# A change to a kernel

A Trainium2 kernel in raw Bass. Each change is traced through the code before it is run; then its result is given, and at the end why.

## The inputs

From the reference program:

~~~python
D_MODEL = 1024
BATCH = 1
SEQ = 1024
DEPTH = 2
N_META = 16
CONV_CH = 512
CONV_K = 31
ATT_HEADS = 8
HEAD_DIM = 64
ATT_WIDTH = ATT_HEADS * HEAD_DIM
IDX_HEADS = 8
IDX_DIM = 64
TOPK_MAX = 256
Q_BLOCK = 128
ROPE_THETA = 10000.0
AB_SPLIT_WIDTHS = (CONV_CH, CONV_CH, ATT_WIDTH, ATT_WIDTH, ATT_WIDTH, IDX_HEADS * IDX_DIM, IDX_DIM, IDX_HEADS)
RNN_WIDTH = 1280
RNN_BLOCKS = 10
RNN_BLOCK_W = RNN_WIDTH // RNN_BLOCKS
RNN_CONV_K = 4
RG_C = 8.0
N_GROUPS = 4
EXPERTS_PER_GROUP = 8
N_EXPERTS = N_GROUPS * EXPERTS_PER_GROUP
TOP_K_INNER = 2
D_EXPERT = 512
EXPERT_BLOCK = 128
LN_EPS = 1e-5
DN_ALPHA = (2 * DEPTH) ** 0.25
DN_BETA = (8 * DEPTH) ** -0.25
N_EVEN = (DEPTH + 1) // 2
N_ODD = DEPTH // 2
kernel_name = 'hybrid_conv_dsa_rglru_hmoe'
~~~

The reference program's inputs, by name, type and shape:

~~~text
x: float32 [1, 1024, 1024]
meta_tokens: float32 [16, 1024]
ab_w_in: float32 [1, 1024, 3144]
ab_conv_w: float32 [1, 31, 512]
ab_conv_b: float32 [1, 512]
ab_ln_g: float32 [1, 512]
ab_ln_b: float32 [1, 512]
ab_w_out: float32 [1, 1024, 1024]
c_w_in: float32 [1, 1024, 2560]
c_conv_w: float32 [1, 4, 1280]
c_conv_b: float32 [1, 1280]
c_gate_a_w: float32 [1, 10, 128, 128]
c_gate_a_b: float32 [1, 1280]
c_gate_x_w: float32 [1, 10, 128, 128]
c_gate_x_b: float32 [1, 1280]
c_lambda: float32 [1, 1280]
c_w_out: float32 [1, 1280, 1024]
moe_router_group_w: float32 [2, 1024, 4]
moe_router_group_b: float32 [2, 4]
moe_router_expert_w: float32 [2, 1024, 32]
moe_router_expert_b: float32 [2, 32]
moe_w_gate: float32 [2, 32, 1024, 512]
moe_w_up: float32 [2, 32, 1024, 512]
moe_w_down: float32 [2, 32, 512, 1024]
ln_mix_g: float32 [2, 1024]
ln_mix_b: float32 [2, 1024]
ln_ffn_g: float32 [2, 1024]
ln_ffn_b: float32 [2, 1024]
~~~

## The kernel

This version passes the check below. Parts that the changes do not touch are left out, as marked.

~~~python
from contextlib import ExitStack
import numpy as np
import concourse.bass as bass
from concourse import mybir
ALU = mybir.AluOpType
ACT = mybir.ActivationFunctionType
F32 = mybir.dt.float32
F32R = mybir.dt.float32r
BF16 = mybir.dt.bfloat16
I32 = mybir.dt.int32
U32 = mybir.dt.uint32
X = mybir.AxisListType.X
P = 128
# ... lines 14 to 16 left out
SEQ = 1024
T = META + SEQ
# ... lines 19 to 22 left out
CT = CONV_CH // P
# ... lines 24 to 28 left out
NG, EPG, NE = 4, 8, 32
# ... lines 30 to 32 left out
UNIT = P // 2
MAXU = (2 * T + NE * (UNIT - 1)) // UNIT
MAXC = -(-MAXU // 2)
# ... lines 36 to 48 left out
PH = 8
NPH = T // PH
SHIFTS = -(-(CONV_K + PH - 1) // PH)
CG = CONV_CH * PH // P
# ... lines 53 to 57 left out
C_ROW = C_IB + MAXC
# ... lines 59 to 63 left out
UNUSED = 4096
# ... lines 65 to 78 left out
    def __init__(self, eng, sem, base=0):
        self.eng, self.sem, self.base, self.n = eng, sem, base, 0
    def link(self, ins):
        self.n += 1
        ins.then_inc(self.sem, 1)
        self.eng.wait_ge(self.sem, self.base + self.n)
# ... lines 85 to 101 left out
    def sb(self, name, shape, dtype=F32, side=None):
        return self.stack.enter_context(self.nc.sbuf_tensor(name, shape, dtype, side=side))
    def ps(self, name, shape):
        return self.stack.enter_context(self.nc.psum_tensor(name, shape, F32))
    def sem(self, name):
        self.sems.append(self.nc.alloc_semaphore(name))
        return self.sems[-1]
# ... lines 109 to 112 left out
def project_pairs(nc, name, hT_hi, hT_lo, w_d, pair0, loops, act_step, step, last_step, steps, store, extra,
                  weights, beside, beside_act, prefetch, behind_act, behind_pool):
    with Ctx(nc) as c:
# ... lines 116 to 124 left out
        used, stored, finished = (c.sem(name + n) for n in ("_used", "_stored", "_finished"))
# ... lines 126 to 129 left out
        def _(sp):
            def load(p):
                for s in range(2):
                    sp.wait_ge(lo_done[s], p)
                    sp.dma_start(raw[:, s, :], w_d[bass.ds(p + pair0, 1), :, s, :].rearrange("a p n -> (a p) n")
                                 ).then_inc(w_loaded[s], 16)
            def store_pair(p):
                sp.wait_ge(used, p + 2)
                store(sp, tmp, p, stored)
            for s in range(2):
                sp.sem_inc(w_loaded[s], 16)
            sp.sem_inc(stored, STORE_INC)
# ... lines 142 to 151 left out
            sp.wait_ge(stored, STORE_INC * (n_stored + 1))
        @block.scalar
        def _(act):
# ... lines 155 to 162 left out
            for s in range(2):
                act.sem_inc(taken[s], 1)
                act.sem_inc(hi_done[s], 1)
            beside_act(act, 0)
            for kind, (a, b) in enumerate(loops):
# ... lines 168 to 176 left out
        def lows_and_steps(eng):
# ... lines 178 to 181 left out
            def work(kind, p, steps0):
# ... lines 183 to 187 left out
                if kind == 0:
                    eng.wait_ge(stored, p * STORE_INC + STORE_INC)
# ... lines 190 to 192 left out
            eng.sem_inc(used, 1)
            for s in range(2):
                eng.sem_inc(lo_done[s], 1)
            base = 0
            split_lo(1, 0)
            for kind, (a, b) in enumerate(loops):
# ... lines 199 to 229 left out
    first, last = min(-(-a // PH) * PH, b), b // PH * PH
    return [(i, j) for i, j in ((a, first), (first, last), (last, b)) if j > i]
def rotary_pairs(nc, name, hT_hi, hT_lo, w_pairs_d, pair0, loops, cs, rot_d, rot0, glu=None, **kw):
    def extra(c):
        return {"u": c.sb(name + "_u", [P, 2, TP]), "ro": c.sb(name + "_ro", [P, 2, TP])}
    def store(eng, t, r, stored):
        for h4 in range(4):
            eng.dma_start(rot_d[bass.ds(r + rot0, 1), h4, :, :, :].rearrange("a h p n -> (a p) h n"),
                          t["ro"][32 * h4:32 * h4 + 32, :, :]).then_inc(stored, 16)
# ... lines 239 to 254 left out
    def last_step(eng, gates, ps, p):
        tile = glu_tile(glu, p - loops[0][1])
        for j in range(3):
            for a, b in phase_runs(j * TC, min((j + 1) * TC, T)):
                r, n = a % PH, a // PH
                rows = min(PH, b - a)
                by_phase = lambda x: x.rearrange("p (n r) -> p r n", r=rows)
                last = eng.tensor_tensor(tile[:, r:r + rows, n:n + (b - a) // rows], by_phase(gates[:, a:b]),
# ... lines 263 to 281 left out
def index_and_gates(nc, hT_d, hT_hi, hT_lo, w_d, cs, cos_d, sin_d, small, const, logits, rot_d, stage, score, qi, glu, weights, relu_out):
# ... lines 283 to 290 left out
    with Ctx(nc) as c:
# ... lines 292 to 300 left out
        h_hi_done, h_lo_done, w_hi_done, w_lo_done, tile_mm, taken, turned, stored, cs_loaded, small_loaded, zeroed, chain = (
            c.sem("qki_" + n) for n in ("h_hi", "h_lo", "w_hi", "w_lo", "mm", "taken", "turned", "stored", "cs", "small", "zeroed", "chain"))
# ... lines 303 to 313 left out
        def _(sp):
# ... lines 315 to 325 left out
            def store(i):
                sp.wait_ge(turned, i + 1)
                for h4 in range(4):
                    sp.dma_start(rot_d[ROT_QI + ORDER_P[i], h4, :, :, :].rearrange("h p n -> p h n"), ro[32 * h4:32 * h4 + 32, :, :]
                                 ).then_inc(stored, 16)
# ... lines 331 to 349 left out
            sp.wait_ge(stored, STORE_INC)
# ... lines 351 to 354 left out
            sp.wait_ge(stored, 2 * STORE_INC)
# ... lines 356 to 360 left out
            sp.wait_ge(stored, 3 * STORE_INC)
# ... lines 362 to 442 left out
        def _(dve):
# ... lines 444 to 451 left out
            def rotate(i):
                cos, sin = cs[:, 0, :], cs[:, 1, :]
                dve.wait_ge(taken, 2 * i + 2)
                if i:
                    dve.wait_ge(stored, STORE_INC * i)
# ... lines 457 to 506 left out
            for n, (b, h0, heads) in enumerate(SCORE_UNITS):
# ... lines 508 to 608 left out
class Keys:
    STEPS = 3
    BEFORE = 2
    def __init__(self, c):
        self.thr, self.cand, self.cnt, self.need = (c.sb(n, [P, 8], U32) for n in ("thr", "cand", "cnt", "need"))
    def in_psum(self, c):
        ps = c.ps("key_ps", [P, 512])
        self.most, self.keep, self.bit = ps[:, 0:8], ps[:, 8:16].bitcast(U32), ps[:, 16:24].bitcast(U32)
    def search(self, dve, step, counted, act_counted, score, junk):
        thr, cand, keep, bit = self.thr[:, 0:NPICK], self.cand[:, 0:NPICK], self.keep[:, 0:NPICK], self.bit[:, 0:1]
        cnt = lambda a, b: self.cnt[:, a:b].bitcast(F32)
        ours = [(n, b) for n, b in enumerate(PICKED) if b not in ON_ACT]
        ch = Chain(dve, step)
        for n, b in enumerate(PICKED):
# ... lines 623 to 626 left out
        for i in range(KEY_BITS):
# ... lines 628 to 631 left out
            for k, (n, b) in enumerate(ours):
# ... lines 633 to 805 left out
    at, norm_at, k = [None] * N, [], 0
# ... lines 807 to 820 left out
UNIT_OF = {n: u for u, ns in enumerate(UNITS) for n in ns}
# ... lines 822 to 825 left out
GROUP_IN = {n: g for g, n in enumerate(GROUP_ROUNDS, FIRST_GROUPS)}
# ... lines 827 to 831 left out
def first_loads(pre, rot_d, band_d, band_loaded, loaded):
    b_raw = pre[:, 0:BAND_RING * SHIFTS * P].rearrange("p (s n) -> p s n", s=BAND_RING)
    raw = pre[:, RAW_AT:].rearrange("p (s n) -> p s n", s=2)
    def load_head(sp, h):
        for j, row in enumerate((ROT_Q, ROT_K)):
# ... lines 837 to 841 left out
def attention_and_conv(nc, first, band_loaded, loaded, const, v, score, oT, glu4, cb, lnp, a_d, aT, ahead, w_out_d):
    at, norm_at = group_order()
    turned_before = [sum(len(key_groups(b)) for _, b in STEPS[:n]) for n in range(N + 1)]
    with Ctx(nc) as d:
# ... lines 846 to 855 left out
        mean, half = d.sb("conv_mean", [P, NPH]), d.sb("conv_half", [P, 2 * CG])
# ... lines 857 to 869 left out
        stored = [d.sem(f"conv_stored{t}") for t in range(CT)]
# ... lines 871 to 887 left out
        def groups(n, early):
            part = slice(0, EARLY_GROUPS) if early else slice(EARLY_GROUPS, None)
            return list(enumerate(key_groups(STEPS[n][1]), at[n]))[part]
# ... lines 891 to 894 left out
        def _(sp):
# ... lines 896 to 912 left out
            def store_tile(t):
                sp.wait_ge(swished, t + 1)
                for r in range(PH):
                    sp.dma_start(a_d[P * t:P * (t + 1), :, :].rearrange("(g c) r n -> c g r n", c=GC)[:, :, r, :],
                                 glu4[GC * r:GC * (r + 1), W4 * t:W4 * (t + 1), PAD:]).then_inc(stored[t], 16)
            def load_tile(t):
                sp.wait_ge(stored[t], 16 * PH)
# ... lines 920 to 928 left out
        def _(pool):
            def split(h, part):
                s, j = h % 2, part // 2
                hi, lo, rows = ((qs, qs, slice(64, P)), (k_hi, k_lo, slice(0, P)))[j]
# ... lines 933 to 938 left out
                else:
                    pool.wait_ge(hi_done, 2 * (h - 1) + j + 1)
                    pool.tensor_tensor(lo[rows, s, :], raw[rows, j, :], hi[rows, s, :].bitcast(F32), ALU.subtract
                                       ).then_inc(lo_done, 1)
                    pool.wait_ge(lo_done, 2 * h + j + 1)
            def line(g):
                pool.wait_ge(turned_on, g + 1)
                pool.tensor_scalar(group(g), group(g), half[:, g:g + 1], half[:, CG + g:CG + g + 1], ALU.mult, ALU.add
                                   ).then_inc(lined, 1)
            pool.tensor_scalar(half[:], lnp[:], 0.5, None, ALU.mult).then_inc(halved, 1)
# ... lines 949 to 1050 left out
        def _(act):
# ... lines 1052 to 1054 left out
            def beside(n):
# ... lines 1056 to 1070 left out
                if 0 <= t < CT:
# ... lines 1072 to 1075 left out
                    for i in range(W4):
                        g = W4 * t + i
                        act.activation(spare[:, t % 2, i, :], group(g), ACT.Tanh, bias=half[:, CG + g:CG + g + 1],
                                       scale=half[:, g:g + 1]).then_inc(turned_on, 1)
# ... lines 1080 to 1087 left out
            def p_high(n, early):
# ... lines 1089 to 1091 left out
                for k, js in groups(n, early):
                    act.wait_ge(t_mm, k + 1)
                    rows = key_rows(n)
                    src = t_ps[k % 2][0:rows, 0:len(js) * P].rearrange("p (j q) -> p j q", q=P)[:, :, 0:q]
                    act.activation(pT[0:rows, n % 2, js[0]:js[-1] + 1, 0, 0:q], src, ACT.Copy).then_inc(p_hi_done, 1)
# ... lines 1097 to 1126 left out
        def _(dve):
# ... lines 1128 to 1135 left out
            def p_low(n, early):
# ... lines 1137 to 1139 left out
                for k, js in groups(n, early):
                    dve.wait_ge(p_hi_done, turned_before[n] + k - at[n] + 1)
                    rows = key_rows(n)
                    src = t_ps[k % 2][0:rows, 0:len(js) * P].rearrange("p (j q) -> p j q", q=P)[:, :, 0:q]
                    two = pT[0:rows, n % 2, js[0]:js[-1] + 1, :, 0:q]
# ... lines 1145 to 1219 left out
def layer_norm_rows(dve, ch, x, add_rows, between, stat, gb, q, out, out_free, var_done, root_done, normed, n):
    for j, a in enumerate(HALVES):
# ... lines 1222 to 1236 left out
class Picks:
    def __init__(self, c):
        self.oh = c.sb("pick_o", [P, 2, NB, NE], side=RIGHT)
        self.both, self.run = (c.sb("pick_" + n, [P, NB, NE], BF16, side=RIGHT) for n in ("both", "run"))
# ... lines 1241 to 1244 left out
    def work(self, c, name):
        self.g8, self.e8 = c.sb(name + "_pg8", [P, 8]), c.sb(name + "_pe8", [P, 8])
        self.g_at, self.e_at = c.sb(name + "_pga", [P, 8], U32), c.sb(name + "_pea", [P, 8], U32)
# ... lines 1248 to 1272 left out
        last = pe.matmul(out, self.tri[:, 0, :], self.both[:, b, :], start=True, stop=b == first)
# ... lines 1274 to 1277 left out
        sel, at, at_i = work
# ... lines 1279 to 1309 left out
def mix_out(nc, name, const, srcs, w_d, resid_d, gb_d, wr_d, rb_d, h_d, sum_d, logits, picks, first, ahead, first_parts, scratch=None):
# ... lines 1311 to 1317 left out
    def first_piece(i):
        at = next(at for at, (_, _, ks, _) in enumerate(src_tiles) if starts[i] < ks.stop)
# ... lines 1320 to 1329 left out
    with Ctx(nc) as c:
        S, H, A = ahead.split, len(ahead.homes), len(ahead.raw)
# ... lines 1332 to 1345 left out
        place_work = (c.sb(name + "_sel", [P, 2, NB, NE]), c.sb(name + "_at", [P, 2, NB]), c.sb(name + "_ati", [P, 2, NB], I32))
        var_done, root_done = c.sem(name + "_vd"), c.sem(name + "_rtd")
        p_loaded = c.sem(name + "_pl")
        r_loaded, stored = ([c.sem(name + f"_{what}{s}") for s in range(2)] for what in ("rl", "sd"))
# ... lines 1350 to 1357 left out
        def _(sp):
# ... lines 1359 to 1366 left out
            for n, b in enumerate(blocks):
# ... lines 1368 to 1371 left out
        def _(pool):
            for n, b in enumerate(blocks):
                pool.wait_ge(normed, 2 * n + 2)
                for dst in (h_d, sum_d):
                    pool.dma_start(dst[tok0(b) - row0:tok0(b) - row0 + toks(b), :], h2[n % 2][0:toks(b), :]).then_inc(stored[n % 2], 16)
            for s in range(2):
                pool.wait_ge(stored[s], 32 * len(blocks[s::2]))
        @block.scalar
        def _(act):
# ... lines 1381 to 1399 left out
            for n, b in enumerate(blocks):
# ... lines 1401 to 1411 left out
        def _(dve):
# ... lines 1413 to 1441 left out
            for n, b in enumerate(blocks):
# ... lines 1443 to 1454 left out
                def out_free():
                    if n >= 2:
                        dve.wait_ge(stored[n % 2], 32 * (n // 2))
# ... lines 1458 to 1461 left out
                dve.sem_inc(res_used, 1)
# ... lines 1463 to 1470 left out
        def _(pe):
            def product(n, beside=None):
# ... lines 1473 to 1478 left out
                for i, (k, j) in enumerate(order):
# ... lines 1480 to 1499 left out
            def router(n):
                q = toks(blocks[n])
                if n:
                    pe.wait_ge(l_done, n)
                for k in range(KC):
                    if k % 4 == 0:
                        pe.wait_ge(t_taken, 2 * n + k // 4 + 1)
                    last = pe.matmul(l_ps[0:q, 0:NL], hT[:, k, 0:q], wr[:, k, :], start=(k == 0), stop=(k == KC - 1))
                last.then_inc(l_mm, 1)
            def rank(n):
                pe.wait_ge(chosen, n + 1)
                if n:
                    pe.wait_ge(rank_read, n)
                picks.count(pe, rank_ps[:, 0:NE], blocks[n], first).then_inc(rank_mm, 1)
            product(0)
            pe.wait_ge(p_loaded, 64)
            for n in range(N - 1):
                last = n == N - 2
                def beside(i):
                    if i == TURN_AT:
                        if n:
                            rank(n - 1)
                        if not last:
                            turn(n)
                product(n + 1, beside)
                if last:
                    turn(n)
                router(n)
            turn(N - 1)
            router(N - 1)
EXPERT_CHUNK, EXPERT_CHUNKS = 2048, 6
BEFORE_CHANGE, BEHIND_CHANGE = slice(0, 2), slice(2, None)
SUM_CHUNKS, GAIN_CHUNK = (2, 3, 8, 9, 4), 5
KEPT_CHUNKS = SUM_CHUNKS + (GAIN_CHUNK,)
class Rest:
    def __init__(self, c, name, bank, sets):
        self.kept = c.sb(name + "_kept", [P, 4, EXPERT_CHUNK], F32R)
        self.bank = bank
        self.acc = [bank[:, 0:2, :], bank[:, 4:6, :]][0:sets]
    def y_hi(self, e):
        return self.kept[:, 0, e * D:(e + 1) * D]
    def y_lo(self, e):
        return self.kept[:, 2, e * D:(e + 1) * D]
    def place(self, e):
        return self.kept[:, 1 + 2 * e, 0:T]
    def products(self, pe, n, at, q, outputs):
        for j in range(2):
            for e in outputs:
                w, out = self.place(e)[:, at:at + q], self.acc[n % len(self.acc)][0:q, j, :]
                pe.matmul(out, w, self.y_hi(e)[:, HALVES[j]], start=e == 0, stop=False)
                last = pe.matmul(out, w, self.y_lo(e)[:, HALVES[j]], start=False, stop=e == 1)
        return last
class Sums:
    def __init__(self, c, name, raw, sum_d, gb_d, first, out0):
        self.raw, self.sum_d, self.gb_d, self.out0 = raw, sum_d, gb_d, out0
        self.blocks = list(range(first, NB))
        self.gains_loaded = c.sem(name + "gbl")
        self.loaded = [c.sem(name + f"xl{n}") for n in range(len(self.blocks))]
    def rows(self, n):
        return self.raw[0:toks(self.blocks[n]), KEPT_CHUNKS.index(SUM_CHUNKS[n // 2]), (n % 2) * D:(n % 2) * D + D]
    def gain(self, j):
        return self.raw[:, KEPT_CHUNKS.index(GAIN_CHUNK), j * D:(j + 1) * D]
    def load_gains(self, sp):
        for j in range(2):
            sp.dma_start(self.gain(j), self.gb_d[j:j + 1, :].broadcast_to([P, D])).then_inc(self.gains_loaded, 16)
    def load_rows(self, sp, part):
        for n in range(len(self.blocks))[part]:
            b = self.blocks[n]
            at = tok0(b) - self.out0
            sp.dma_start(self.rows(n), self.sum_d[at:at + toks(b), :]).then_inc(self.loaded[n], 16)
def experts(nc, name, const, picks, h_d, sum_d, wg_d, wu_d, wd_d, first, kept_raw, sums, rest=None):
    NCH = EXPERT_CHUNKS
    nb = NB - first
    B = slice(first, NB)
    n_tok = T if first == 0 else SEQ
    HALF = (slice(0, UNIT), slice(UNIT, P))
    with Ctx(nc) as c:
        own_chunks = [i for i in range(2 * NCH) if i not in KEPT_CHUNKS]
        own_raw = c.sb(name + "own", [P, len(own_chunks), EXPERT_CHUNK])
        raw = [kept_raw[:, KEPT_CHUNKS.index(i), :] if i in KEPT_CHUNKS else own_raw[:, own_chunks.index(i), :] for i in range(2 * NCH)]
# ... lines 1580 to 1586 stand in the diff
        g_c, g_e, oh, tmp, at_p, over, is_l, is_h = t3("_gc", NG), picks.g_e, picks.oh, picks.gap, picks.at_p, picks.over, picks.is_l, picks.is_h
        gs, m1 = c.sb(name + "_gs", [P, NB, 1]), c.sb(name + "_m1", [P, NB, 1])
        sel = c.sb(name + "_sel", [P, 2, NB, NE])
        nblk, pend, pst, one32, below = (c.sb(name + n, [P, NE]) for n in ("_nb", "_pe", "_ps", "_o3", "_be"))
        cnt_i, half_i, half_f = c.sb(name + "_ci", [P, NE], I32), c.sb(name + "_hi", [P, 1], I32), c.sb(name + "_hf", [P, 1])
        start_of, at_r, at_b = c.sb(name + "_so", [P, 2, NB]), c.sb(name + "_ar", [P, 2, NB]), c.sb(name + "_ab", [P, 2, NB, 2])
        at_i = c.sb(name + "_ai", [P, 2, NB], I32)
        in_b, is_pf = c.sb(name + "_inb", [P, 2, NB, 2, MAXC], BF16), c.sb(name + "_ispf", [P, 2, NB, UNIT])
        wide_done = c.sem(name + "_wide")
        gates, is_g, by_slot = t3("_gates", 2), c.sb(name + "_isg", [P, 2, NB, 2, MAXC]), c.sb(name + "_bys", [P, MAXC])
        pair_i, tok_i = c.sb(name + "_pair", [P, MAXC], I32), c.sb(name + "_tok", [P, MAXC], I32)
        N_AT, H_AT, E_AT, R_AT = 0, 1, 2, 2 + MAXU
        of_blk, row = c.sb(name + "_ofb", [P, 1]), c.sb(name + "_row", [1, R_AT + MAXU])
        meta_i = c.sb(name + "_meta", [1, R_AT + MAXU], I32)
        bank = c.ps(name + "banks", [P, 8, 512]) if rest is None else rest.bank
        g_ps, u_ps, ht_ps = (bank[:, i, :] for i in (2, 3, 6))
        y_ps, xt_ps = bank[:, 0:2, :], bank[:, 4:6, :]
        landed = [c.sem(name + f"_landed{i}") for i in range(2 * NCH)]
        chain, act_sem, count_mm, rank_mm, rank_read, placed, hot_b, slots_mm, blk_done, blk_mm, listed, indexed, hot_g, by_slot_mm, by_slot_done = (
            c.sem(name + n) for n in ("_c", "_a", "_cm", "_m", "_rr", "_pld", "_hb", "_sm", "_bd", "_bm", "_ls", "_in", "_hg", "_bym", "_byd"))
        primed, x_half = c.sem(name + "_primed"), c.sem(name + "_xhf")
# ... lines 1608 to 1614 stand in the diff
        block = c.block()
        def last_y(e, j):
            return y_ps[:, j, :] if e == 0 else (g_ps, u_ps)[j][:]
        def columns_but_two(eng):
            eng.wait_ge(listed, 1)
            return eng.snap(eng.value_load(meta_i[0:1, N_AT:N_AT + 1], min_val=NE // 2 - 2, max_val=MAXC - 2))
        @block.sync
        def _(sp):
            def load(i, s, e, new=None, into=None):
                into = NCH * s + (i if into is None else into)
                r = 4 if i < 4 else 2
                w, at = (wg_d, wu_d, wd_d)[i // 2], (i % 2) * r
                src = w[bass.ds(e, 1), :, :].rearrange("a (p c) n -> (a p) c n", p=P)[:, at:at + r, :]
                dst = raw[into].rearrange("p (c n) -> p c n", c=r)
                if new is None:
                    sp.dma_start(dst, src).then_inc(landed[into], 16)
                else:
                    sp.dma_start(dst, src, cond=new).then_inc(landed[into], 16)
            def expert_of(u):
                return sp.value_load(meta_i[0:1, bass.ds(u + E_AT, 1)], min_val=0, max_val=NE - 1)
            def reload(chunks, g):
                e = [expert_of(u) for u in (g, g + half)]
                new = [sp.value_load(meta_i[0:1, bass.ds(u + R_AT, 1)], min_val=0, max_val=1) for u in (g, g + half)]
                for i in chunks:
                    sp.wait_ge(used[i], g)
                    for s in range(2):
                        load(i, s, e[s], new[s])
            for i in range(NCH):
                load(i, 0, 0)
            m = columns_but_two(sp)
            half = sp.snap(sp.value_load(meta_i[0:1, H_AT:H_AT + 1], min_val=NE // 2, max_val=MAXC))
            e = expert_of(half)
            for i in range(NCH):
                load(i, 1, e)
            reload(WG + WU, 1)
            reload(WG + WU, 2)
            reload(WD, 1)
            with sp.Fori(2, m + 1) as g:
                reload(WG + WU, g + 1)
                reload(WD, g)
            e = [expert_of(u) for u in (m + 1, m + 1 + half)]
            for i in WD:
                sp.wait_ge(used[i - 4], m + 2)
                for s in range(2):
                    load(i, s, e[s], into=i - 4)
# ... lines 1660 to 1669 stand in the diff
                sums.load_gains(sp)
        @block.gpsimd
        def _(pool):
# ... lines 1673 to 1688 stand in the diff
            pool.memset(x[:], 0.0).then_inc(x_zero, 1)
            pool.wait_ge(x_zero, 2)
            pool.wait_ge(indexed, 1)
            gather(tok_i[:, 0:1]).then_inc(x_in, 16)
            pool.wait_ge(primed, 16)
            pool.sem_inc(y_free, 1)
            pool.wait_ge(x_tr, 1)
            gather(tok_i[:, 1:2]).then_inc(x_in, 16)
            pool.wait_ge(x_tr, 2)
            gather(tok_i[:, 2:3]).then_inc(x_in, 16)
            m = columns_but_two(pool)
            before_m = pool.snap(m - 1)
            with pool.Fori(0, before_m) as g:
                pool.wait_ge(x_tr, g + 3)
                pool.tensor_copy(ix[:], tok_i[:, bass.ds(g + 3, 1)]).then_inc(ix_done, 1)
                pool.wait_ge(ix_done, g + 1)
                pool.sem_inc(ix_taken, 1)
                gather(ix[:, 0:1]).then_inc(x_in, 16)
# ... lines 1707 to 1725 stand in the diff
        def _(act):
            def take_x(g):
                act.wait_ge(x_tr, g + 1)
                act.activation(xt[:, 0:4, :].rearrange("p k n -> p (k n)"), xt_ps[:, 0, :], ACT.Copy).then_inc(xt_first, 1)
            def silu(g):
                act.wait_ge(g_mm, g + 1)
                act.activation(sg[:], g_ps[:], ACT.Silu).then_inc(sg_done, 1)
            def take_h(g):
                act.wait_ge(h_tr, g + 1)
                act.activation(ht[:].rearrange("p k n -> p (k n)"), ht_ps[:], ACT.Copy).then_inc(ht_done, 1)
            def take_y(g):
                act.wait_ge(y_mm, g + 1)
                act.wait_ge(y_free, g + 1)
                act.activation(y[:], y_ps[:].rearrange("p a n -> p (a n)"), ACT.Copy, scale=by_slot[:, bass.ds(g, 1)]).then_inc(y_taken, 1)
            def turn(g):
                take_h(g)
                silu(g + 1)
                take_x(g + 2)
                take_y(g)
            def last_turn(m):
                take_h(m)
                silu(m + 1)
                act.wait_ge(h_tr, m + 2)
                act.activation(xt[:, 0:FE // P, :].rearrange("p k n -> p (k n)"), ht_ps[:], ACT.Copy).then_inc(ht_done, 1)
                if rest is None:
                    take_y(m)
                    act.wait_ge(y_mm, m + 2)
                    for j, ps in enumerate((g_ps, u_ps)):
                        ins = act.activation(x[:, 512 * j:512 * j + 512], ps[:], ACT.Copy, scale=by_slot[:, bass.ds(m + 1, 1)])
                    ins.then_inc(y_taken, 1)
                else:
                    act.wait_ge(kept, 1)
                    for e in range(2):
                        act.wait_ge(y_mm, m + 1 + e)
                        for j in range(2):
                            act.activation(rest.y_hi(e)[:, HALVES[j]], last_y(e, j), ACT.Copy, scale=gate2[:, e:e + 1]).then_inc(kept_hi, 1)
            act.activation(g_c[:, B, :], g_e[:, B, :], ACT.Exp).then_inc(act_sem, 1)
            act.activation(tmp[:, B, :], tmp[:, B, :], ACT.Exp).then_inc(act_sem, 1)
            act.wait_ge(x_half, 1)
            act.activation(xt[:, 0:4, :].rearrange("p k n -> p (k n)"), xt_ps[:, 0, :], ACT.Copy).then_inc(xt_first, 1)
            act.wait_ge(placed, 1)
            for j in range(2):
                act.activation(is_pf[:, j, B, :], is_h[:, j, B, :], ACT.Sign, scale=-1.0).then_inc(wide_done, 1)
            silu(0)
            act.wait_ge(u_mm, 1)
            take_x(1)
            m = columns_but_two(act)
            with act.Fori(0, m) as g:
                turn(g)
            last_turn(m)
        @block.vector
        def _(dve):
            ch = Chain(dve, chain)
            link = ch.link
            def grid(t, j, Bs):
                m = 2 * (Bs.stop - Bs.start)
                return (const[:, C_IB:C_IB + MAXC].rearrange("p (a n) -> p a n", a=1).broadcast_to([P, m, MAXC]),
                        at_b[:, j, Bs, :].rearrange("p b (s n) -> p (b s) n", n=1).broadcast_to([P, m, MAXC]),
                        t[:, j, Bs, :, :].rearrange("p b s n -> p (b s) n"))
            def units_of(Bs):
                link(dve.scalar_tensor_tensor(at_b[:, :, Bs, 0], start_of[:, :, Bs], float(UNIT), over[:, :, Bs], ALU.mult, ALU.add))
                link(dve.tensor_scalar(at_b[:, :, Bs, 1], at_b[:, :, Bs, 0], half_f[:, 0:1], None, ALU.subtract))
                for j in range(2):
                    ib, of, out = grid(in_b, j, Bs)
                    dve.tensor_tensor(out, ib, of, ALU.is_equal).then_inc(hot_b, 1)
            def route():
                early, late = slice(first, NB - LATE), slice(NB - LATE, NB)
                link(dve.memset(one32[:], 1.0))
                dve.wait_ge(count_mm, 1)
                link(dve.tensor_scalar(cnt_i[:], xt_ps[:, 1, 0:NE], float(UNIT - 1), None, ALU.add))
                link(dve.tensor_scalar(cnt_i[:], cnt_i[:], 6, None, ALU.arith_shift_right))
                link(dve.tensor_scalar(nblk[:], cnt_i[:], 1.0, None, ALU.max))
                link(dve.tensor_tensor_scan(pend[:], one32[:], nblk[:], 0.0, ALU.mult, ALU.add))
                link(dve.tensor_scalar(half_i[:], pend[:, NE - 1:NE], 1.0, None, ALU.add))
                link(dve.tensor_scalar(half_i[:], half_i[:], 1, None, ALU.arith_shift_right))
                link(dve.tensor_scalar(half_f[:], half_i[:], float(UNIT), None, ALU.mult))
                link(dve.tensor_tensor(pst[:], pend[:], nblk[:], ALU.subtract))
                link(dve.tensor_tensor(sel[:, :, B, :], oh[:, :, B, :], pst[:].rearrange("p (j b e) -> p j b e", j=1, b=1).broadcast_to(
                    [P, 2, nb, NE]), ALU.mult))
                link(dve.tensor_reduce(start_of[:, :, B], sel[:, :, B, :], X, ALU.add))
                units_of(early)
                dve.wait_ge(rank_mm, 1)
                picks.place(dve, link, const, (sel, at_r, at_i), xt_ps[:, 0, 0:LATE * NE], late, first, rank_read, 1, placed)
                units_of(late)
                link(dve.tensor_scalar(below[:], pend[:], const[:, C_ROW:C_ROW + 1], None, ALU.is_le))
                dve.tensor_reduce(of_blk[:], below[:], X, ALU.add).then_inc(blk_done, 1)
                dve.wait_ge(slots_mm, 1)
                link(dve.tensor_scalar(pair_i[:], ht_ps[:, 0:MAXC], float(UNUSED), None, ALU.add))
                dve.tensor_scalar(tok_i[:], pair_i[:], 1, None, ALU.logical_shift_right).then_inc(indexed, 1)
                dve.wait_ge(blk_mm, 1)
                link(dve.tensor_scalar(row[0:1, E_AT:E_AT + MAXU], u_ps[0:1, 0:MAXU], float(NE - 1), None, ALU.min))
                link(dve.tensor_scalar(row[0:1, N_AT:N_AT + 1], half_i[0:1, :], -2.0, None, ALU.add))
                link(dve.tensor_copy(row[0:1, H_AT:H_AT + 1], half_i[0:1, :]))
                link(dve.memset(row[0:1, R_AT:R_AT + 1], 1.0))
                link(dve.tensor_tensor(row[0:1, R_AT + 1:R_AT + MAXU], row[0:1, E_AT + 1:E_AT + MAXU],
                                       row[0:1, E_AT:E_AT + MAXU - 1], ALU.not_equal))
                dve.tensor_copy(meta_i[:], row[:]).then_inc(listed, 1)
            def gate_values():
                dve.wait_ge(act_sem, 2)
                link(dve.tensor_reduce(gs[:, B, :], g_c[:, B, :], X, ALU.add))
                link(dve.reciprocal(gs[:, B, :], gs[:, B, :]))
                link(dve.tensor_scalar(m1[:, B, :], tmp[:, B, :], 1.0, None, ALU.add))
                link(dve.reciprocal(m1[:, B, :], m1[:, B, :]))
                link(dve.scalar_tensor_tensor(gates[:, B, 0:1], m1[:, B, :], 1.0 / ALPHA, gs[:, B, :], ALU.mult, ALU.mult))
                link(dve.tensor_tensor(gates[:, B, 1:2], gates[:, B, 0:1], tmp[:, B, :], ALU.mult))
                if first == 0:
                    link(dve.tensor_scalar(gates[:, 0, :], gates[:, 0, :], const[:, C_META:C_META + 1], None, ALU.mult))
                for j in range(2):
                    ib, of, out = grid(is_g, j, B)
                    link(dve.tensor_tensor(out, ib, of, ALU.is_equal))
                    by_row = is_g[:, j, B, :, :].rearrange("p b s n -> p b (s n)")
                    dve.tensor_tensor(by_row, by_row, gates[:, B, j:j + 1].broadcast_to([P, nb, 2 * MAXC]), ALU.mult).then_inc(hot_g, 1)
            def slot_gates():
                dve.wait_ge(by_slot_mm, 1)
                dve.tensor_copy(by_slot[:], y_ps[:, 0, 0:MAXC]).then_inc(by_slot_done, 1)
            def take_x(g):
                dve.wait_ge(x_tr, g + 1)
                dve.tensor_copy(xt[:, 4:8, :].rearrange("p k n -> p (k n)"), xt_ps[:, 1, :]).then_inc(xt_second, 1)
            def hidden(g):
                dve.wait_ge(sg_done, g + 1)
                dve.wait_ge(u_mm, g + 1)
                if not (isinstance(g, int) and g == 0):
                    dve.wait_ge(h_tr, g)
                dve.tensor_tensor(hid[:].rearrange("p (c r) -> p c r", r=P), sg[:].rearrange("p (r c) -> p c r", r=P),
                                  u_ps[:].rearrange("p (r c) -> p c r", r=P), ALU.mult).then_inc(hid_done, 1)
            def turn(g):
                hidden(g + 1)
                take_x(g + 2)
            def last_turn(m):
                hidden(m + 1)
                if rest is not None:
                    keep(m)
            def keep(m):
                at = Chain(dve, at_chain)
                dve.tensor_copy(gate2[:], by_slot[:, bass.ds(m, 2)]).then_inc(kept, 1)
                at.link(dve.tensor_copy(tok_f[:], tok_i[:, bass.ds(m, 2)]))
                for e in range(2):
                    at.link(dve.tensor_scalar(tok_n[:, e, :], const[:, C_IB:C_IB + 2 * (NB - 1):2], -1.0, tok_f[:, e:e + 1], ALU.mult, ALU.add))
                    dve.tensor_tensor(rest.place(e)[:, 0:SEQ].rearrange("p (n j) -> p n j", j=P),
                                      const[:, C_I128:C_I128 + P].rearrange("p (n j) -> p n j", n=1).broadcast_to([P, NB - 1, P]),
                                      tok_n[:, e, :].rearrange("p (n j) -> p n j", j=1).broadcast_to([P, NB - 1, P]), ALU.is_equal
                                      ).then_inc(kept, 1)
                for e in range(2):
                    for j in range(2):
                        dve.wait_ge(kept_hi, 2 * e + j + 1)
                        dve.scalar_tensor_tensor(rest.y_lo(e)[:, HALVES[j]], last_y(e, j), gate2[:, e:e + 1],
                                                 rest.y_hi(e)[:, HALVES[j]].bitcast(F32), ALU.mult, ALU.subtract).then_inc(kept, 1)
                dve.wait_ge(kept, 7)
            route()
            gate_values()
            take_x(0)
            hidden(0)
            slot_gates()
            dve.wait_ge(u_mm, 1)
            take_x(1)
            m = columns_but_two(dve)
            with dve.Fori(0, m) as g:
                turn(g)
            last_turn(m)
        @block.tensor
        def _(pe):
            def both(out, stat, chunk, a, start, stop):
                for s in range(2):
                    last = pe.matmul(out[HALF[s], :], stat[:, HALF[s]], raw[NCH * s + chunk][:, a], start=start, stop=stop)
                return last
            def weights_of(i, g):
                for s in range(2):
                    pe.wait_ge(landed[NCH * s + i], g * 16 + 16)
            def transpose_x(g):
                pe.wait_ge(x_in, g * 16 + 16)
                if not (isinstance(g, int) and g == 0):
                    pe.wait_ge(xt_first, g)
                    pe.wait_ge(xt_second, g)
                for k in range(KC):
                    last = pe.transpose(xt_ps[:, k // 4, (k % 4) * P:(k % 4) * P + P], x[:, k:D:KC],
                                        const[:, C_ID:C_ID + P])
                    if k == 3 and isinstance(g, int) and g == 0:
                        last.then_inc(x_half, 1)
                last.then_inc(x_tr, 1)
            def transpose_h(g):
                pe.wait_ge(hid_done, g + 1)
                if not (isinstance(g, int) and g == 0):
                    pe.wait_ge(ht_done, g)
                for k in range(4):
                    last = pe.transpose(ht_ps[:, k * P:(k + 1) * P], hid[:, k * P:(k + 1) * P], const[:, C_ID:C_ID + P])
                last.then_inc(h_tr, 1)
            def up(i, g):
                ps = (g_ps, u_ps)[i // 2]
                if i < 2:
                    pe.wait_ge((xt_first, xt_second)[i], g + 1)
                weights_of(i, g)
                for k in range(4 * (i % 2), 4 * (i % 2) + 4):
                    last = both(ps, xt[:, k, :], i, slice((k % 4) * FE, (k % 4 + 1) * FE), k == 0, k == KC - 1)
                last.then_inc(used[i], 1)
            def down(g, beside=None):
                pe.wait_ge(ht_done, g + 1)
                if not (isinstance(g, int) and g == 0):
                    pe.wait_ge(y_taken, g)
# ... lines 1924 to 1932 left out
            def last_down(m):
                pe.wait_ge(ht_done, m + 2)
                for k in range(FE // P):
# ... lines 1936 to 1938 left out
                    for j, ps in enumerate((g_ps, u_ps)):
                        a = slice((k % 2) * D + j * 512, (k % 2) * D + j * 512 + 512)
                        last = both(ps, xt[:, k, :], i, a, k == 0, k == 3)
                last.then_inc(y_mm, 1)
# ... lines 1943 to 1958 left out
            def slots(j, b, start, stop):
                for table, opens, ends in ((is_l, start, False), (is_h, False, stop)):
                    for s in range(2):
                        last = pe.matmul(ht_ps[HALF[s], 0:MAXC], table[:, j, b, :], in_b[:, j, b, s, :], start=opens, stop=ends)
# ... lines 1963 to 1983 left out
            for j in range(2):
                pe.wait_ge(hot_g, j + 1)
                pe.wait_ge(wide_done, j + 1)
                for b in range(first, NB):
                    for s in range(2):
                        last = pe.matmul(y_ps[HALF[s], 0, 0:MAXC], is_pf[:, j, b, :], is_g[:, j, b, s, :], start=j == 0 and b == first,
# ... lines 1990 to 1999 left out
            down(m, beside=lambda: transpose_h(pe.snap(m + 1)))
# ... lines 2001 to 2030 left out
def combine(nc, name, const, sums, out_d, hT_hi, hT_lo, beside, odd):
    blocks, x = sums.blocks, sums.rows
    N = len(blocks)
    with Ctx(nc) as c:
# ... lines 2035 to 2037 left out
        stored = c.sem(name + "so")
# ... lines 2039 to 2048 left out
        def _(sp):
            sums.load_rows(sp, BEHIND_CHANGE)
            beside(sp)
            for n, b in enumerate(blocks):
                at = tok0(b) - sums.out0
                sp.wait_ge(normed, n + 1)
                sp.dma_start(out_d[at:at + toks(b), :], x(n)).then_inc(stored, 16)
            sp.wait_ge(stored, 16 * N)
# ... lines 2057 to 2144 left out
def last_norm(nc, name, const, sums, rest, out_d):
    blocks, x = sums.blocks, sums.rows
    N = len(blocks)
    with Ctx(nc) as c:
# ... lines 2149 to 2151 left out
        stored, bias_in, gain_in, eps_in, acc_mm, added, mean_done, square_done, root_done, scales, gained, scaled, normed, last_normed = (
# ... lines 2153 to 2159 left out
        def _(sp):
            for n in (*range(N - 3), N - 2, N - 3, N - 1):
# ... lines 2162 to 2165 left out
                sp.dma_start(out_d[P * n:P * n + P, :], x(n)).then_inc(stored, 16)
            sp.wait_ge(stored, 16 * N)
# ... lines 2168 to 2238 left out
def gates_in(n):
    if n in LAST_GATES:
        done = sum(len(steps) for m, steps in LAST_GATES.items() if m < n)
        return {step: (RT - 1, done + i) for i, step in enumerate(LAST_GATES[n])}
# ... lines 2243 to 2245 left out
def gated_recurrence(nc, const, hT_hi, hT_lo, w_pairs_d, odd, wab, wab_loaded, rp, gate, ahead, w_out_d):
    B_A, B_X, LAM, CB, CW = 0, RT, 2 * RT, 3 * RT, 4 * RT
    NT, NU = len(ODD_TILES), len(GATE_UNITS)
    with Ctx(nc) as c:
# ... lines 2250 to 2257 left out
        conv_d, gate_mm, sig_d, act_d, e_d, sq_d, ix_d, h_d, y_d = (
            c.sem("rg_" + n) for n in ("cd", "mm", "sg", "ad", "ed", "sq", "ix", "h", "y"))
        block = c.block()
        @block.sync
        def _(sp):
            for n, (t, s) in enumerate(ODD_TILES):
# ... lines 2264 to 2301 left out
        def _(act):
# ... lines 2303 to 2314 left out
            def sigmoids(t):
                if t >= 2:
                    act.wait_ge(h_d, t - 1)
                for i, (j, a0, n) in enumerate(GATE_UNITS):
# ... lines 2319 to 2363 left out
        def _(dve):
# ... lines 2365 to 2394 left out
            for n, by in enumerate((8.0, -8.0, -16.0)):
# ... lines 2396 to 2433 left out
def trunk(nc, A, out):
# ... lines 2435 to 2439 left out
    with Ctx(nc, part=True) as g:
# ... lines 2441 to 2507 left out
        with Ctx(nc, part=True) as c:
            with Ctx(nc) as d:
                with Ctx(nc) as e:
# ... lines 2511 to 2519 left out
                    def load_odd(sp):
                        for n, (t, s) in enumerate(ODD_TILES[:2]):
# ... lines 2522 to 2533 left out
def lay_out(i):
# ... lines 2535 to 2543 left out
    def rotary(m):
        m4 = m.reshape(D, HEADS, 2, 32)
        return [tuple(m4[:, 4 * t:4 * t + 4, half, :].reshape(D, P) for half in range(2)) for t in range(2)]
    ki_wi = [np.tile(ki[:, 32 * half:32 * half + 32], (1, 4)) for half in range(2)]
# ... lines 2548 to 2566 left out
    const[:, C_IB:C_IB + MAXC] = UNIT * np.arange(MAXC)
    const[:, C_ROW] = r
    const[:, C_META] = r < META
    for first in range(2):
        for b in range(first, NB):
            for j in range(2):
                at = 2 * (first * NB + b) + j
                const[:, C_PAIR + at] = np.where(r < toks(b), 2 * (tok0(b) - tok0(first)) - UNUSED, 0)
# ... lines 2575 to 2611 left out
~~~

## The check

Each version is built for the chip and then run in the instruction-level simulator with its race detector on. The run must end, and the outputs must be finite and agree with the reference within bounds. A version can fail by a data race, a semaphore race, a deadlock, NaN or inf, wrong values, a read of memory that it has not written, or a refusal by the build. The simulator fills memory that was never written with NaN and refuses most reads of bytes that still belong to an earlier tile.

## Change 1, to the kernel above

~~~diff
--- before.py
+++ after.py
@@ -1580,7 +1580,7 @@
         x, xt = c.sb(name + "x", [P, D]), c.sb(name + "xt", [P, KC, P])
         sg, hid, ht = c.sb(name + "sg", [P, FE]), c.sb(name + "hid", [P, FE]), c.sb(name + "ht", [P, FE // P, P])
         y = c.sb(name + "y", [P, D])
-        ix, sx = c.sb(name + "ix", [P, 1], I32), c.sb(name + "sx", [P, 1], I32)
+        ix, sx = c.sb(name + "ix", [P, 1], I32), c.sb(name + "sx", [P, 2], I32)
         tok_f, tok_n, gate2 = c.sb(name + "_tf", [P, 2]), c.sb(name + "_tn", [P, 2, NB - 1]), c.sb(name + "_g2", [P, 2])
         def t3(n, w):
             return c.sb(name + n, [P, NB, w])
@@ -1608,7 +1608,8 @@
         x_zero, ix_done, sx_done, ix_taken, sx_taken, x_in, x_tr, xt_first, xt_second, g_mm, u_mm, sg_done, hid_done, h_tr, ht_done = (
             c.sem(name + n) for n in ("_xz", "_ix", "_sx", "_ixt", "_sxt", "_x_in", "_x_tr", "_xt1", "_xt2", "_g_mm", "_u_mm", "_sg", "_hid",
                                       "_h_tr", "_ht"))
-        y_mm, y_taken, y_stored, y_free = (c.sem(name + n) for n in ("_y_mm", "_y_taken", "_y_stored", "_y_free"))
+        y_mm, y_taken, y_free = (c.sem(name + n) for n in ("_y_mm", "_y_taken", "_y_free"))
+        y_stored = [c.sem(name + f"_y_stored{s}") for s in range(2)]
         kept_hi, kept, at_chain = c.sem(name + "_kh"), c.sem(name + "_kd"), c.sem(name + "_atc")
         used = [c.sem(name + "_us0"), g_mm, c.sem(name + "_us2"), u_mm, c.sem(name + "_us4"), y_mm]
         WG, WU, WD = (0, 1), (2, 3), (4, 5)
@@ -1660,10 +1661,10 @@
             if rest is None:
                 sp.wait_ge(used[5], m + 1)
                 sums.load_gains(sp)
-                sp.wait_ge(y_stored, m * 16 + 32)
+                sp.wait_ge(y_stored[1], m * 16 + 32)
                 sums.load_rows(sp, BEFORE_CHANGE)
             else:
-                sp.wait_ge(y_stored, m * 16)
+                sp.wait_ge(y_stored[1], m * 16)
                 sp.wait_ge(used[3], m + 2)
                 sums.load_rows(sp, slice(0, 8))
                 sp.wait_ge(used[5], m + 1)
@@ -1673,16 +1674,19 @@
             def gather(at, rows=x):
                 return pool.indirect_dma_start(rows[:], None, h_d, bass.IndirectOffsetOnAxis(at.bitcast(U32), 0),
                                                bounds_check=n_tok - 1, oob_is_err=False)
-            def scatter(g):
-                at = pool.snap(g)
+            def scatter(g, rows=y):
+                at, stored = pool.snap(g), pool.snap(g * 16 + 16)
                 pool.wait_ge(y_taken, g + 1)
-                pool.tensor_copy(sx[:], tok_i[:, bass.ds(at, 1)]).then_inc(sx_done, 1)
-                pool.wait_ge(sx_done, g + 1)
+                for s, half in enumerate(HALF):
+                    pool.tensor_copy(sx[half, s:s + 1], tok_i[half, bass.ds(at, 1)]).then_inc(sx_done, 1)
+                pool.wait_ge(sx_done, g * 2 + 2)
                 pool.sem_inc(sx_taken, 1)
-                pool.indirect_dma_start(sum_d, bass.IndirectOffsetOnAxis(sx[:, 0:1].bitcast(U32), 0), y[:], None,
-                                        bounds_check=n_tok - 1, oob_is_err=False, compute_op=ALU.add).then_inc(y_stored, 16)
-                pool.wait_ge(y_stored, g * 16 + 16)
+                for s in range(2):
+                    pool.indirect_dma_start(sum_d, bass.IndirectOffsetOnAxis(sx[:, s:s + 1].bitcast(U32), 0), rows[:], None,
+                                            bounds_check=n_tok - 1, oob_is_err=False, compute_op=ALU.add).then_inc(y_stored[s], 16)
+                    pool.wait_ge(y_stored[s], stored)
                 pool.sem_inc(y_free, 1)
+            pool.memset(sx[:], UNUSED)
             pool.memset(ix[:], 0).then_inc(x_zero, 1)
             pool.wait_ge(x_zero, 1)
             gather(ix[:, 0:1], y).then_inc(primed, 16)
@@ -1707,19 +1711,9 @@
                 scatter(g)
             scatter(before_m)
             if rest is None:
-                last = pool.snap(m + 1)
-                pool.wait_ge(x_tr, m + 2)
-                pool.tensor_copy(ix[:], tok_i[:, bass.ds(last, 1)]).then_inc(ix_done, 1)
                 scatter(m)
-                pool.wait_ge(ix_done, m)
-                pool.sem_inc(ix_taken, 1)
-                pool.wait_ge(y_taken, m + 2)
-                pool.sem_inc(sx_taken, 1)
-                pool.indirect_dma_start(sum_d, bass.IndirectOffsetOnAxis(ix[:, 0:1].bitcast(U32), 0), x[:], None,
-                                        bounds_check=n_tok - 1, oob_is_err=False, compute_op=ALU.add).then_inc(y_stored, 16)
+                scatter(m + 1, x)
                 pool.drain()
-                pool.wait_ge(y_stored, m * 16 + 32)
-                pool.sem_inc(y_free, 1)
             else:
                 pool.drain()
         @block.scalar
~~~

### Trace

1. The hunks in order.
 - `sx` grows from `[P, 1]` to `[P, 2]` I32, four more bytes per partition.
 - `y_stored` becomes a list of two semaphores. `y_mm`, `y_taken` and `y_free` stay.
 - The sync queue's two waits move to `y_stored[1]`, with targets m*16+32 (`rest is None`) and m*16 (otherwise).
 - `scatter(g, rows=y)` now makes two half copies into `sx`, waits for `sx_done` at 2g+2, and issues two accumulating DMAs with a wait after each.
 - A `pool.memset(sx[:], UNUSED)` is added before the memset of `ix`.
 - In the tail, the block that used `ix` for column m+1 goes and `scatter(m + 1, x)` replaces it. An `x_tr` wait, an `ix_done` increment and wait, and an `ix_taken` increment go with it.

2. Contents of `sx`. The memset puts 4096 in both columns. `HALF` is (0:64, 64:128), so s=0 writes `sx[0:64, 0:1]` and s=1 writes `sx[64:128, 1:2]`. No later copy touches `sx[64:128, 0]` or `sx[0:64, 1]`, so they stay 4096 on every trip. Each DMA reads a whole column, half token rows and half 4096. All those bytes are written before the first read.

3. Is 4096 dropped by the bounds check? The check is `bounds_check=n_tok - 1`, at most 1039, with `oob_is_err=False`. Empty slots in the old program already carry 4096 shifted right by one, 2048, and are dropped the same way. Both values are above 1039. A whole-row offset for 4096 is 4096*1024 elements, about 16 MiB in bytes, which does not wrap to a small address in 32 bits. The s=0 DMA adds only rows 0 to 63 of `y`, the s=1 DMA only rows 64 to 127. Every row is added exactly once.

4. The added memset has no increment. Is it ordered before the first copy into `sx` and before the first DMA read? Its neighbour is `pool.memset(ix[:], 0).then_inc(x_zero, 1)`, followed by `pool.wait_ge(x_zero, 1)`. The GPSIMD page of the Trainium skill warns that consecutive Pool instructions are no barrier between cores. It also says that each core takes N+1 only after its own share of N, and that completion of an instruction needs all eight cores with writes drained. Completion of the `ix` memset therefore implies that every core has finished its share of the `sx` memset. The wait at `x_zero` 1 covers both, and every `scatter` comes later.

5. The two half copies. They read `tok_i[0:64, at]` and `tok_i[64:128, at]`, written by the vector engine before `indexed`, which the pool has waited for. The destinations are disjoint. Source and destination start on the same partition, 0 or 64. Both are SBUF int32 operands, legal on this engine, and the values lie below 2^24, so the copy is exact even through fp32. No PSUM is involved.

6. Counts of `sx_done`. For g=0 two increments bring it to 2 and the wait is 0*2+2=2. For g=1 it is 4 against 4. With m=20, the middle g=10 gives 22 against 22. The last, g=21, gives 44 against 44. Neither copy of g can be counted for g+1, as the pool waits before proceeding, and the target needs both copies. Largest case: T=1040, MAXU=(2080+2016)//64=64, MAXC=32, m at most 30, final value 64.

7. Counts of `y_stored`. Each scatter adds 16 to each semaphore. `stored` is g*16+16: 16 at g=0, 32 at g=1, 176 at g=10. Only one DMA is in flight on each semaphore, so the partial increments of two DMAs cannot mix, the hazard that the DMA page of the Trainium skill describes. For `rest is None` the scatters run over 0..m+1, so `y_stored[1]` ends at (m+2)*16 = m*16+32, what the sync queue awaits. Otherwise they run over 0..m-1: the loop covers 0..m-2 and `scatter(before_m)` covers m-1. The end value is m*16, again the awaited one.

8. Does the sync queue need `y_stored[0]` too? The s=1 DMA is issued only after `pool.wait_ge(y_stored[0], stored)`. Its completion therefore follows that of the s=0 DMA, and waiting on `y_stored[1]` carries both before `load_rows` reads `sum_d`.

9. Could the two adds collide on a DRAM row? Column g holds unit g in the lower half and unit g+half in the upper, and one token may sit in both. The s=0 DMA has completed before s=1 is issued, so the second reads the updated row. Within one half only one unit's tokens occur, so indices repeat only among the dropped entries. The sum is the mathematical one; only the order of floating adds may differ.

10. Reuse of `sx` and `y`. The copies of g+1 into `sx` come after both DMAs of g have been awaited. `y` is released by `pool.sem_inc(y_free, 1)` after both. The priming increment gives 1 and scatter 0 gives 2, so `take_y(1)`, waiting for 2, writes `y` only after both reads. One release per scatter keeps the old totals: m+3 with the last column.

11. The tail with `x`. Could the last gather into `x` still be running, now that the `x_tr` wait at m+2 is gone? The gathers are columns 0, 1, 2 and g+3 for g=0..m-2, the last being m+1. `transpose_x` waits for `x_in` before reading `x`, and the scalar engine writes `x` only after `act.wait_ge(h_tr, m + 2)` and the last `y_mm`, both behind that transpose on the tensor queue. The tensor page of the Trainium skill has matmuls complete in program order. The removed wait protected the rewriting of `ix` after its gather, and `ix` is no longer rewritten there.

12. Is `x` complete before `scatter(m + 1, x)`? That call waits for `y_taken` m+2. `take_y` for 0..m gives m+1, and the increment on the second activation into `x` gives m+2. The first activation is ahead of it on the strict FIFO of that engine. The removed `ix_done` wait was at m; the increments left are the loop's m-1, whose waits end at `pool.wait_ge(ix_done, g + 1)`, m-1 for g=m-2. Nothing waits for the missing one in the printed lines. `sx_taken` receives m+2 as before.

13. Expressions. `at` for m+1 is at most 31, inside `tok_i`'s 32 columns. `stored` is snapped on the pool queue that uses it, at most 512. `half` inside `scatter` is local and does not touch the sync function's `half`. Each name, `HALF` and `UNUSED` included, is defined. One extra semaphore and four bytes are small additions. Lines 2001 to 2030 are left out; the verdict does not rest on them.

14. Nothing found fails. The riskiest new access is the DMA read of the untouched halves of `sx`, set by a memset with no increment of its own; `pool.wait_ge(x_zero, 1)` closes it. What remains is a small doubt over build resources such as extra pool registers. The forecast is that the version ends with matching outputs.

Verdict before the run: it passes the check (chance of passing: 87 in 100).

### Result

The version failed with a data race.

~~~text
RaceCondition: Serialization hazard (Pool instruction with Q7 core 4 reading SBUF partitions 64-79 then Pool instruction with Q7 core 0 reading SBUF partitions 64-79): the earlier instruction completes at semaphore $153 >= 64 and engine Pool has only waited for $153 >= 48 when the current instruction issues; two Q7 cores both reading, or both writing, the same 16 SBUF partitions at the same time can corrupt data and hang the Pool engine (seen on trn2 hardware). Make the Pool engine wait for the earlier instruction's completion before it issues the current one.
Earlier instruction:
I-9335 :  PL DMACopy out=[dt.float32@e0x_set:[[1024, 128], [1, 1024]]] in=[dt.float32@h1_set:[[1024, 1040], [1, 1024]], dt.uint32@e0ix_set:[[1, 128], [1, 1]], R[Pool_val_1039_9333]] queue=qPoolDynamic mode=Copy oob_is_err=False cce_op=AluOpType.bypass single_packet=False ant_dge_precooked=False  update:S[e0_x_in]+=16
Current instruction:
I-9342 :  PL TensorCopy out=[dt.int32@e0sx_set+129:[[2, 64], [1, 1]]] in=[dt.int32@e0_tok_set:R[Pool_tmp_9347][[32, 64], [1, 1]]]  update:S[e0_sx]++1
~~~

## Trying a fix

The earlier line, I-9335, is the loop's first gather: three gathers bring `e0_x_in` to 48, it completes at 64. `pool.wait_ge(x_tr, g + 3)` implies only 48. The current line, I-9342, is the change's s=1 copy in `scatter(0)`: offset 129 in rows of 2 is partition 64, column 1. Q7 cores count from the operand's start partition, so core 0 reads `tok_i` partitions 64-79 while the gather's core 4 may still read them in `ix`. Step 5 checked equal starts, not cores. A repair must start every Pool operand at partition 0. Copying all rows into column 1, then overwriting its lower half with `UNUSED`, gives the same column. Waiting for the gather instead would give up its overlap. No other half copy is added by the change.

~~~diff
--- before.py
+++ after.py
@@ -1678,7 +1678,9 @@
                 at, stored = pool.snap(g), pool.snap(g * 16 + 16)
                 pool.wait_ge(y_taken, g + 1)
-                for s, half in enumerate(HALF):
-                    pool.tensor_copy(sx[half, s:s + 1], tok_i[half, bass.ds(at, 1)]).then_inc(sx_done, 1)
-                pool.wait_ge(sx_done, g * 2 + 2)
+                for s, rows_in in enumerate((HALF[0], slice(0, P))):
+                    pool.tensor_copy(sx[rows_in, s:s + 1], tok_i[rows_in, bass.ds(at, 1)]).then_inc(sx_done, 1)
+                pool.wait_ge(sx_done, g * 3 + 2)
+                pool.memset(sx[HALF[0], 1:2], UNUSED).then_inc(sx_done, 1)
+                pool.wait_ge(sx_done, g * 3 + 3)
                 pool.sem_inc(sx_taken, 1)
                 for s in range(2):
~~~

Both copies and the memset now start at partition 0, so each core stays on its own 16 partitions beside a running gather. The wait at 3g+2 puts the memset after the full copy, and 3g+3 puts it before the DMAs; the largest count is 96. Column 0 keeps 4096 in its upper half, column 1 regains it below. The risks are the extra register expression and a later fault in the tail that this one hid. Chance of passing: 85 in 100.

The patched version ran through, but was refused by a rule of the check.

~~~text
negative_wait: it waits on a semaphore against a negative constant, or a register that may be negative, for which a chip waits for ever: leave such a wait out: ['Pool_tmp_15096', 'Pool_tmp_9381']
~~~

### A second try, on top of the first

The run ended, so the two-core fault is gone; the first patch fell short in its own new wait. The message names one Pool register for each of two numbering ranges, likely one for each build of `experts`. `scatter(before_m)` is printed once per build, and `before_m` is m-1. With g=m-1, the targets g+1, g*16+16 and g*3+3 become m, 16m and 3m, but `g*3 + 2` becomes 3m-1. Its real value is at least 41, since m is at least 14, yet the register likely is judged as one that may be negative, because a constant of 2 is smaller than the factor 3. The change's own `g * 2 + 2` had no such form. In `scatter`, constants no smaller than their factor would repair it. One priming increment of `sx_done` moves both targets up by one, to 3m and 3m+1, without another semaphore.

~~~diff
--- before.py
+++ after.py
@@ -1680,7 +1680,7 @@
                 for s, rows_in in enumerate((HALF[0], slice(0, P))):
                     pool.tensor_copy(sx[rows_in, s:s + 1], tok_i[rows_in, bass.ds(at, 1)]).then_inc(sx_done, 1)
-                pool.wait_ge(sx_done, g * 3 + 2)
+                pool.wait_ge(sx_done, g * 3 + 3)
                 pool.memset(sx[HALF[0], 1:2], UNUSED).then_inc(sx_done, 1)
-                pool.wait_ge(sx_done, g * 3 + 3)
+                pool.wait_ge(sx_done, g * 3 + 4)
                 pool.sem_inc(sx_taken, 1)
                 for s in range(2):
@@ -1689,4 +1689,5 @@
                     pool.wait_ge(y_stored[s], stored)
                 pool.sem_inc(y_free, 1)
+            pool.sem_inc(sx_done, 1)
             pool.memset(sx[:], UNUSED)
             pool.memset(ix[:], 0).then_inc(x_zero, 1)
~~~

The priming gives 1, the two copies of g=0 give 3 and the memset gives 4, matching 3g+3 and 3g+4; each later scatter adds three. No target now has a constant below its factor, so m-1 leaves none with a negative term. The largest count is 97. The previous run ended with no other complaint, so the remaining doubt is whether the named registers are indeed this wait. Chance of passing: 85 in 100.

The patched version passed the check.

The run confirms that the two-core pair and the refused wait are both gone; it was not run on a chip. The patch cures the fault and keeps the gather's overlap, at the price of one memset and one more wait per scatter. "A repair must start every Pool operand at partition 0" is too strong: awaiting the gather would also do. "No other half copy is added by the change" overlooks the s=0 copy, which starts at partition 0 and so keeps each core on its own group. By the printed bounds the target that the first patch gave `scatter(before_m)` was at least 41, so the second patch orders nothing anew; it only removes the form of target that the check refuses. That `experts` is built twice rests on left-out lines.

## Why change 1 failed

The deciding rule is settled for trn2: a Pool compute instruction counts its Q7 cores from the start partition of its operand, and two cores both reading, or both writing, the same 16 partitions at the same time are a hazard. Different tensors do not help, since the hazard goes by partition. The full-height copy of `tok_i` protected these lines before the change: core k served 16k to 16k+15, as in the gather. The hazard is real on trn2, so a chip is exposed as well.

The first patch brought a fault of its own. A wait's target must not be negative, nor held in a register that may be negative, for the check refuses such a wait.

The trace in hindsight. Step 5 went wrong: "Source and destination start on the same partition, 0 or 64" was closed as legal with disjoint destinations. It never asked which Q7 core serves partition 64 when the operand starts there, nor which Pool instruction could still be in flight.

Step 4 quoted the warning about cores but applied it only to the memsets, both full height from partition 0. Step 10 followed `sx` and `y` by buffer, whereas this hazard ignores buffer names. Step 11 listed the gathers correctly but asked only about the tail use of `x`. Step 14 therefore named the wrong riskiest access.

The trace's counts stand for the change as written: `sx_done` at 2g+2, `y_free` at m+3 in all, and m+1 as the last gathered column. In the patched version `sx_done` reaches 3g+4. No run named a second fault in the change itself.

To carry over. When a Pool compute instruction starts at a partition other than 0, as when a full-height one is split, count its Q7 cores from that start partition. Then check that every earlier Pool instruction that may still be reading partitions it reads, or writing partitions it writes, an indirect DMA reading its index column included, has either been awaited or uses the same core for each 16-partition group. When a repair changes a count, put each caller's argument into the new wait target and look for a negative constant.
